# A change to a kernel

A Trainium2 kernel in raw Bass. Each change is traced through the code before it is run; then its result is given, and at the end why.

## The inputs

From the reference program:

~~~python
D_MODEL = 1024
BATCH = 1
SEQ = 512
DEPTH = 1
DEC_BATCH = 1
DEC_SEQ = 256
PAST_LEN = 128
DIL_PAIRS = ((128, 1), (512, 4), (2048, 16))
N_DIL_GROUPS = 3
A_HEADS_PER_GROUP = 4
A_HEADS = N_DIL_GROUPS * A_HEADS_PER_GROUP
A_HEAD_DIM = 64
A_QKV = A_HEADS * A_HEAD_DIM
A_OUT = A_HEADS_PER_GROUP * A_HEAD_DIM
Q_BLOCK = 128
NEG_INF = -1e30
N_REL_BUCKETS = 32
REL_MAX_DISTANCE = 1024
GLA_HEADS = 4
GLA_K_WIDTH = D_MODEL // 2
GLA_V_WIDTH = D_MODEL
GLA_DK = GLA_K_WIDTH // GLA_HEADS
GLA_DV = GLA_V_WIDTH // GLA_HEADS
GATE_RANK = 16
GATE_TAU = 16.0
GLA_CHUNK = 64
N_GROUPS = 4
EXPERTS_PER_GROUP = 8
N_EXPERTS = N_GROUPS * EXPERTS_PER_GROUP
EXPERT_FF = 256
TOP_K_INNER = 2
EPS = 1e-6
SPLITS = (A_QKV, A_QKV, A_QKV, GLA_K_WIDTH, GLA_K_WIDTH, GLA_V_WIDTH, GLA_V_WIDTH, GATE_RANK, GATE_RANK, D_MODEL, D_MODEL)
IN_WIDTH = sum(SPLITS)
kernel_name = 'hybrid_dilated_gla_hmoe_encoder'
_drawn_inputs = setup_inputs
def setup_inputs(seed: int = 0) -> dict:
    key = jax.random.key(seed)
    ks = jax.random.split(key, 24)
    nrm = lambda k, shape, s: jax.random.normal(k, shape, jnp.float32) * s
    L = DEPTH
    return {
        'x_prompt': nrm(ks[0], (BATCH, SEQ, D_MODEL), 1.0),
        'x_sample': nrm(ks[1], (DEC_BATCH, DEC_SEQ, D_MODEL), 1.0),
        'norm_mix': 1.0 + nrm(ks[2], (L, D_MODEL), 0.02),
        'w_in': nrm(ks[3], (L, D_MODEL, IN_WIDTH), D_MODEL ** -0.5),
        'rel_bias': nrm(ks[4], (N_REL_BUCKETS, A_HEADS), 0.5),
        'w_gate_f': nrm(ks[5], (L, GATE_RANK, GLA_K_WIDTH), GATE_RANK ** -0.5),
        'b_gate_f': nrm(ks[6], (L, GLA_K_WIDTH), 0.1),
        'w_gate_b': nrm(ks[7], (L, GATE_RANK, GLA_K_WIDTH), GATE_RANK ** -0.5),
        'b_gate_b': nrm(ks[8], (L, GLA_K_WIDTH), 0.1),
        'gla_norm': 1.0 + nrm(ks[9], (L, GLA_DV), 0.02),
        'w_proj_a': nrm(ks[10], (L, A_OUT, D_MODEL), A_OUT ** -0.5),
        'w_proj_b': nrm(ks[11], (L, GLA_V_WIDTH, D_MODEL), GLA_V_WIDTH ** -0.5),
        'w_out': nrm(ks[12], (L, D_MODEL, D_MODEL), D_MODEL ** -0.5),
        'norm_moe': 1.0 + nrm(ks[13], (L, D_MODEL), 0.02),
        'w_router_group': nrm(ks[14], (L, D_MODEL, N_GROUPS), D_MODEL ** -0.5),
        'b_router_group': nrm(ks[15], (L, N_GROUPS), 0.01),
        'w_router_expert': nrm(ks[16], (L, D_MODEL, N_EXPERTS), D_MODEL ** -0.5),
        'b_router_expert': nrm(ks[17], (L, N_EXPERTS), 0.01),
        'w_exp_gate': nrm(ks[18], (L, N_EXPERTS, D_MODEL, EXPERT_FF), D_MODEL ** -0.5),
        'w_exp_up': nrm(ks[19], (L, N_EXPERTS, D_MODEL, EXPERT_FF), D_MODEL ** -0.5),
        'w_exp_down': nrm(ks[20], (L, N_EXPERTS, EXPERT_FF, D_MODEL), EXPERT_FF ** -0.5),
        'norm_final': 1.0 + nrm(ks[21], (D_MODEL,), 0.02),
    }
def setup_inputs(seed=0):
    import zlib
    import numpy as np
    out = dict(_drawn_inputs(seed))
    spreads = {}
    factors = {'gla_norm': 3.179,
     'b_router_group': 53.866,
     'b_router_expert': 10.261,
     'norm_final': 7.541}
    for name, (base, spread) in spreads.items():
        noise = np.random.default_rng([zlib.crc32(name.encode()), seed]).standard_normal(out[name].shape)
        drawn = base * np.exp(spread * noise) if base else spread * noise
        out[name] = __import__('jax').numpy.asarray(drawn.astype(out[name].dtype))
    for name, factor in factors.items():
        out[name] = (out[name] * factor).astype(out[name].dtype)
    return out
~~~

## The kernel

This version passes the check below. Parts that the changes do not touch are left out, as marked.

~~~python
from contextlib import ExitStack
import concourse.bass as bass
from concourse import mybir
F32, F32R, I32, U32 = mybir.dt.float32, mybir.dt.float32r, mybir.dt.int32, mybir.dt.uint32
ALU = mybir.AluOpType
ACT = mybir.ActivationFunctionType
AX = mybir.AxisListType
P = 128
D = 1024
KD = D // P
S_PROMPT, S_SAMPLE = 512, 256
T = S_PROMPT + S_SAMPLE
NT = T // P
HALF = T // 2
SEQS = ((0, S_PROMPT // P), (S_PROMPT // P, S_SAMPLE // P))
# ... lines 16 to 20 left out
DK, DV = 128, 256
# ... lines 22 to 24 left out
NE, NGRP, EPG, FF = 32, 4, 8, 256
NR = NGRP + NE
WRING = 3
OVER = 11
SLOTS = NE + OVER
EVEN = SLOTS + SLOTS % 2
# ... lines 31 to 41 left out
BANKS = 8
GW = 256
# ... lines 44 to 53 left out
    def __init__(self, kind=None, a=None, b=None, d=None, dest=None, first=None, g=None, h=None, half=None,
                 heads=None, i=None, k=None, ktiles=None, lo=None, n=None, nc=None, q=None, s=None, t=None,
                 u=None, width=None):
        self.kind, self.a, self.b, self.d, self.dest, self.first, self.g = kind, a, b, d, dest, first, g
        self.h, self.half, self.heads, self.i, self.k, self.ktiles, self.lo = h, half, heads, i, k, ktiles, lo
        self.n, self.nc, self.q, self.s, self.t, self.u, self.width = n, nc, q, s, t, u, width
        self.job = self.sc = self.pt = self.pv = self.hi = self.prev = self.seq = None
        self.which = {"kind": kind, "a": a, "d": d, "dest": dest, "first": first, "h": h, "i": i, "s": s}
# ... lines 62 to 84 left out
    glist = groups()
    gnum = {g: n for n, g in enumerate(glist)}
# ... lines 87 to 93 left out
        elif name in ("qkb", "ma", "pa", "mb", "pb"):
# ... lines 95 to 100 left out
        elif name in ("v", "vb", "og", "out"):
# ... lines 102 to 114 left out
    steps.append(S(kind="w", g=1))
# ... lines 116 to 118 left out
        for first, n in SEQS:
# ... lines 120 to 164 left out
        for first, n in SEQS:
# ... lines 166 to 180 left out
    steps.append(S(kind="gstat"))
# ... lines 182 to 205 left out
        if s.kind in ("ws", "ts"):
            s.job = jobs.new("act" if s.dest[0] in act_evacuates else "dve")
            last_of_group[s.g] = s.job
        elif s.kind in ("vec", "pv", "z", "kot", "h2T"):
            s.job = jobs.new("act")
        elif s.kind in ("hT", "sc", "oaT", "state", "intra", "o", "obT", "router", "rank", "table"):
# ... lines 212 to 222 left out
        if s.kind in ("hT", "oaT", "obT"):
# ... lines 224 to 238 left out
def build(nc, A, outs):
    steps, glist, gnum, units, jobs, last_of_group = plan()
# ... lines 241 to 247 left out
    with ctx:
        BASE = 16512
        KB = 1024
        def at(name, shape, dtype, kb):
            off = BASE + int(kb * KB)
            size = 4
            for x in shape[1:]:
                size *= x
            assert off + size <= 229344, (name, off + size)
            return nc.alloc_sbuf_tensor_at(name, shape, dtype, offset=off)
        small = [0]
        def const(name, shape, dtype=F32):
            t = at(name, shape, dtype, small[0] / KB)
            size = 4
            for x in shape[1:]:
                size *= x
            small[0] += -(-size // 32) * 32
            assert small[0] <= 8 * KB, small[0]
            return t
        ident = const("ident", [P, P])
        mask_f = const("mask_f", [P, P], I32)
        mask_b = const("mask_b", [P, P], I32)
# ... lines 270 to 276 stand in the diff
        nmx = const("nmx", [P, NT, NG, AH])
        wgrp = const("wgrp", [P, NT, NG, AH])
        cm = const("cm", [P, NT, AH])
        cden = const("cden", [P, NT, AH])
# ... lines 281 to 310 left out
        vb = at("vb", [P, NT, DV], F32, 154)
# ... lines 312 to 329 left out
        x1 = at("x1", [P, NT, D], F32, 140)
        junk2 = at("junk2", [P, D], F32, 164)
        h2 = at("h2", [P, NT, D], F32, 168)
        g_moe = at("g_moe", [P, D], F32, 192)
        h2T = at("h2T", [P, 2, KD, P], F32, 196)
        wr = at("wr", [P, KD, NR], F32, 204)
        r_bias = at("r_bias", [P, NR], F32, 205.5)
        route_kb = [136.0]
        def route(name, shape, dtype=F32):
            t = at(name, shape, dtype, route_kb[0])
            size = 4
            for x in shape[1:]:
                size *= x
            route_kb[0] += -(-size // 32) * 32 / KB
            return t
# ... lines 345 to 358 stand in the diff
        top_at = route("top_at", [P, NT, 8], U32)
        top2 = route("top2", [P, NT, 8])
        top2_at = route("top2_at", [P, NT, 8], U32)
# ... lines 362 to 369 left out
        before = route("before", [P, NT + 1, NE])
# ... lines 371 to 376 left out
        pos_i = route("pos_i", [P, NT, 2], I32)
# ... lines 378 to 380 left out
        tab = route("tab", [P, SLOTS])
        tab0 = route("tab0", [P, SLOTS])
        over_cmp = route("over_cmp", [1, OVER, NE])
        over_f = route("over_f", [1, OVER + 1])
        assert route_kb[0] <= 203.8125, route_kb
        row_hot = at("row_hot", [P, 2 * NT, P], F32R, 172)
        slot_hot = at("slot_hot", [P, 2 * NT, EVEN], F32R, 178)
# ... lines 388 to 398 stand in the diff
        m_xT_lo = at("m_xT_lo", [P, 2, KD, P], F32R, 180)
        m_a = at("m_a", [P, 2, FF], F32, 188)
        m_sil = at("m_sil", [P, 2, FF], F32, 190)
# ... lines 402 to 404 left out
        y_pair = at("y_pair", [P, NT, 2, D], F32, 8)
        y_fin = at("y_fin", [P, NT, D], F32, 56)
        junk3 = at("junk3", [P, D], F32, 80)
        psum = [ctx.enter_context(nc.psum_tensor(f"bank{b}", [P, 512], F32)) for b in range(BANKS)]
        bank = lambda job: psum[job % BANKS]
        vec_d = nc.dram_tensor("vec_d", (NV * AH, VEC), F32, kind="Internal").ap()
# ... lines 411 to 417 stand in the diff
        rel_in, gmix_in, small_in, gate_in, ggla_in, moe_in = (
            sem("rel_in"), sem("gmix_in"), sem("small_in"), sem("gate_in"), sem("ggla_in"), sem("moe_in"))
        raw_in = [sem("raw_in0"), sem("raw_in1")]
        wg_in = sem("wg_in")
        vec_out, rep_out, table_in = sem("vec_out"), sem("rep_out"), sem("table_in")
        consts = sem("consts")
        mm = sem("mm")
        act_evac, dve_evac = sem("act_evac"), sem("dve_evac")
# ... lines 426 to 434 left out
        gla_sq, gvar, gstd_done, ob_done = sem("gla_sq"), sem("gvar"), sem("gstd_done"), sem("ob_done")
        mhi_done, mlo_done = sem("mhi_done"), sem("mlo_done")
        x1_in = [sem(f"x1_in{i}") for i in range(NT)]
        sq2, var2, std2, h2_done, h2_out = sem("sq2"), sem("var2"), sem("std2"), sem("h2_done"), sem("h2_out")
        act_chain, dve_chain, pool_chain, pe_chain = sem("act_chain"), sem("dve_chain"), sem("pool_chain"), sem("pe_chain")
        rconst, route_neg, route_exp, route_neg2, route_exp2 = (
# ... lines 441 to 455 stand in the diff
        out_done = sem("out_done")
        B_XT, B_GU, B_AT, B_Y = (0, 1), (2, 3), (4, 7), (5, 6)
        LOOPED = 4
        FIRST, TURN = 2, 2 * WRING
# ... lines 460 to 469 left out
        def later(r, u, n):
            return (r + n) % WRING, u + (r + n) // WRING
        def ahead(e, n):
            return not isinstance(e, int) or e + n < NE
        def first(e):
            return isinstance(e, int) and e == 0
# ... lines 476 to 483 left out
        def need(who, eng, s, value):
            if seen.get((eng, s.name), 0) < value:
                seen[eng, s.name] = value
                who.wait_ge(s, value)
# ... lines 488 to 495 left out
        def by_class(dst, src, half):
            parts = []
# ... lines 498 to 505 left out
        def class_tokens(x, s):
            first, n = SEQS[0] if s.i < SEQS[1][0] else SEQS[1]
            ks = slice(KD // 2 * s.half, KD // 2 * (s.half + 1))
# ... lines 509 to 522 left out
        def group_parts(g):
# ... lines 524 to 533 left out
            src = {"pa": A["w_proj_a"], "pb": A["w_proj_b"], "out": A["w_out"]}[name][0]
# ... lines 535 to 537 left out
        for g in range(len(glist)):
            total[g % 2] += 16 * len(group_parts(g))
            raw_value[g] = total[g % 2]
# ... lines 541 to 548 stand in the diff
        @block.sync
        def _(sp):
            E_ = "sp"
            sp.dma_start(onehot[:, :, :], A["const_buckets"].rearrange("b (a n) -> b a n", a=NV)).then_inc(rel_in, 16)
            sp.dma_start(relx[0:NBK, :], A["rel_bias"]).then_inc(rel_in, 16)
# ... lines 554 to 572 left out
            for s in steps:
                if s.kind == "w":
                    for g in (0, 1) if s.g == 0 else (s.g + 1,) if s.g + 1 < len(glist) else ():
                        if g >= 2:
                            need(sp, E_, wlo_done, g - 1)
                        for src, kb, c0, n in group_parts(g):
                            sp.dma_start(raw[:, g % 2, 0:kb, c0:c0 + n],
                                         src.rearrange("(k p) n -> p k n", p=P)).then_inc(raw_in[g % 2], 16)
                    if s.g == 0:
# ... lines 582 to 593 stand in the diff
                    need(sp, E_, probs, last.n + 1)
                    evac_done(sp, E_, last.pv)
                    first, n = SEQS[0] if s.i < SEQS[1][0] else SEQS[1]
# ... lines 597 to 599 left out
                    back = {(2, 0): 1, (2, NT - 1): 2}.get((a, s.i))
                    if back:
                        sp.wait_ge(att_out[back - 1], 16 * NT)
                        sp.dma_start(o_att[:, :, back, :],
                                     bass.AP(att_d.tensor, (back - 1) * T * ROW, [[ROW, P], [P * ROW, NT], [1, ROW]]))\
                          .then_inc(att_in[back - 1], 16)
                if s.kind == "ts" and s.dest == ("out", 0) and s.i == 0:
                    evac_done(sp, E_, last_pb)
# ... lines 608 to 649 stand in the diff
                sp.dma_start(out[0, r * P:(r + 1) * P, :], y_fin[:, i, :]).then_inc(out_done, 16)
            sp.wait_ge(out_done, 16 * NT)
        @block.gpsimd
        def _(pool):
            E_ = "pool"
            def link(ins):
                counts["pool"] += 1
                ins.then_inc(pool_chain, 1)
                pool.wait_ge(pool_chain, counts["pool"])
# ... lines 659 to 665 stand in the diff
            link(pool.memset(mask_f[:, :], 1))
            link(pool.memset(mask_b[:, :], 1))
            link(pool.affine_select(out=mask_f[:, :], in_=mask_f[:, :], compare_op=ALU.is_ge, fill=0,
                                    base=0, pattern=[[1, P]], channel_multiplier=-1))
            link(pool.affine_select(out=mask_b[:, :], in_=mask_b[:, :], compare_op=ALU.is_ge, fill=0,
                                    base=-1, pattern=[[-1, P]], channel_multiplier=1))
# ... lines 672 to 678 left out
            for s in steps:
# ... lines 680 to 719 left out
                elif s.kind == "norm2" and s.i == 0:
# ... lines 721 to 724 left out
                    link(pool.memset(earlier[:, :], 1.0))
                    link(pool.affine_select(out=earlier[:, :], in_=earlier[:, :], compare_op=ALU.is_ge, fill=0.0,
# ... lines 727 to 739 stand in the diff
                need(pool, E_, w_lo_done[x], e + 1)
            evac_done(pool, E_, find(kind="table")[0].job)
# ... lines 742 to 793 stand in the diff
            def mark(ins):
                counts["act"] += 1
                ins.then_inc(act_chain, 1)
# ... lines 797 to 803 stand in the diff
            for s in steps:
                k = s.kind
# ... lines 806 to 826 left out
                elif k in ("hT", "oaT", "obT"):
                    need(act, E_, mm, s.job + 1)
                    if k == "hT":
                        out, src = hT_hi[:, 4 * s.half:4 * s.half + 4, s.i * P:(s.i + 1) * P], bank(s.job)[:, :]
                    elif k == "oaT":
                        out, src = oaT_hi[:, :, s.i * P:(s.i + 1) * P], bank(s.job)[:, 0:2 * P]
                    else:
                        out, src = obT_hi[:, 2 * s.h:2 * s.h + 2, s.i * P:(s.i + 1) * P], bank(s.job)[:, 0:2 * P]
                    act.activation(out, src.rearrange("p (k t) -> p k t", t=P), ACT.Copy).then_inc(hi_done, 1)
                elif k in ("ws", "ts") and jobs.by[s.job] == "act":
# ... lines 837 to 839 left out
                    if k == "ws":
                        src, tok = b_[:, 0:HALF], slice(s.s * HALF, (s.s + 1) * HALF)
# ... lines 842 to 943 left out
                elif k == "norm2":
# ... lines 945 to 949 left out
                    act.activation(std[:, i:i + 1], rstd[:, i:i + 1], ACT.Sqrt).then_inc(std2, 1)
                elif k == "h2T":
                    need(act, E_, mm, s.job + 1)
                    act.activation(h2T[:, s.i % 2, 4 * s.half:4 * s.half + 4, :],
                                   bank(s.job)[:, :].rearrange("p (k t) -> p k t", t=P), ACT.Copy).then_inc(act_evac, 1)
# ... lines 955 to 968 stand in the diff
                if not (isinstance(e, int) and e < ring):
                    act.wait_ge(gu_mm, e + (1 - ring))
# ... lines 971 to 974 left out
            def silu(e, p, ring):
                act.wait_ge(gu_mm, e + 1)
                if not (isinstance(e, int) and e < ring):
                    act.wait_ge(a_done, e + (1 - ring))
                act.activation(m_sil[:, p, :], psum[B_GU[p]][:, 0:FF], ACT.Silu).then_inc(silu_done, 1)
            def hi_a(e, p, ring):
                act.wait_ge(at_mm, e + 1)
                if not (isinstance(e, int) and e < ring):
# ... lines 983 to 1007 stand in the diff
                act.activation(junk3[:, :], x1[:, i, :], ACT.Square, accum_out=ss[:, i:i + 1]).then_inc(sq3, 1)
                act.wait_ge(sq3, i + 1)
                act.activation(std[:, i:i + 1], ss[:, i:i + 1], ACT.Sqrt, scale=1.0 / D, bias=eps[:, 0:1]).then_inc(std3, 1)
        @block.tensor
        def _(pe):
# ... lines 1013 to 1016 left out
            def product3(out, pairs, split=None):
                n = len(pairs)
                for j, (l_hi, l_lo, r_hi, r_lo) in enumerate(pairs):
                    if split is not None:
                        need(pe, E_, split, j + 1)
                    pe.matmul(out, l_hi, r_hi, start=j == 0, stop=False)
                    pe.matmul(out, l_hi, r_lo, start=False, stop=False)
                    ins = pe.matmul(out, l_lo, r_hi, start=False, stop=j == n - 1)
                return ins
            for s in steps:
# ... lines 1027 to 1133 left out
                elif k == "o":
# ... lines 1135 to 1139 left out
                    parts = []
# ... lines 1141 to 1177 left out
            def xt(e, p, k):
                pe.wait_ge(x_gathered[p], k * 16 + 16)
                if not (isinstance(e, int) and e == 0):
                    pe.wait_ge(xt_lo, e)
                for c in range(KD):
# ... lines 1183 to 1198 stand in the diff
                    pe.wait_ge(at_lo, e + (1 - ring))
                for c in range(2):
                    ins = pe.transpose(psum[B_AT[p]][:, c * P:(c + 1) * P], m_a[:, p, c * P:(c + 1) * P], ident[:, :])
                ins.then_inc(at_mm, 1)
            def down(e, p, r):
# ... lines 1204 to 1207 left out
                for half in range(2):
                    cols = slice(half * 512, (half + 1) * 512)
                    ins = product3(psum[B_Y[half]][:, :],
                                   [(m_aT_hi[:, p, j, :], m_aT_lo[:, p, j, :], m_hi["down"][:, p, j, cols],
                                     m_lo["down"][:, r, j, cols]) for j in range(2)])
                ins.then_inc(y_mm, 1)
            need(pe, E_, dve_evac, jobs.count["dve"])
# ... lines 1215 to 1232 stand in the diff
        @block.vector
        def _(dve):
            E_ = "dve"
            def mark(ins):
                counts["dve"] += 1
                ins.then_inc(dve_chain, 1)
            def settle():
                need(dve, E_, dve_chain, counts["dve"])
            def link(ins):
                mark(ins)
                settle()
            wide = lambda x, n: x.rearrange("p (i o) -> p i o", o=1).broadcast_to([P, NT, n])
            for s in steps:
# ... lines 1246 to 1334 left out
                elif k == "comb":
# ... lines 1336 to 1341 left out
                    for a in range(NG):
                        ins = dve.tensor_tensor(mx[:, :, a, :], mx[:, :, a, :], cm[:, :, :], ALU.subtract)
# ... lines 1344 to 1415 left out
                elif k == "norm2":
                    i = s.i
                    need(dve, E_, sq2, i + 1)
                    dve.tensor_scalar(rstd[:, i:i + 1], ss[:, i:i + 1], 1.0 / D, EPS, ALU.mult, ALU.add).then_inc(var2, 1)
# ... lines 1420 to 1427 stand in the diff
                    i = s.i
                    if i == 0:
                        link(dve.memset(l_grp[:, :, :], -3e38))
                    mark(dve.tensor_tensor(l_grp[:, i, 0:NGRP], b_[:, 0:NGRP], r_bias[:, 0:NGRP], ALU.add))
                    dve.tensor_tensor(l_exp[:, i, :], b_[:, NGRP:NR], r_bias[:, NGRP:NR], ALU.add).then_inc(dve_evac, 1)
                elif k == "route":
# ... lines 1434 to 1466 left out
                    for i in range(NT):
                        ins = dve.tensor_tensor(before[:, i + 1, :], before[:, i, :], both[:, i, :], ALU.add)
# ... lines 1469 to 1483 left out
                elif k == "place":
# ... lines 1485 to 1498 left out
                    link(dve.scalar_tensor_tensor(both[:, :, :], it, float(P), both[:, :, :], ALU.mult, ALU.add))
                    for j in range(2):
# ... lines 1501 to 1507 stand in the diff
                    link(dve.tensor_scalar(slot_f[:, :, :], slot_f[:, :, :], 1.0 / P, None, ALU.mult))
                    need(dve, E_, h2_out, 16 * NT)
                    need(dve, E_, mm, find(kind="h2T")[-1].job + 1)
                    pairs = lambda x, n: x[:, :, :].rearrange("p i (j o) -> p (i j) o", o=1).broadcast_to([P, 2 * NT, n])
                    row = lambda n: iota_row[:, 0:n].rearrange("p (o n) -> p o n", o=1).broadcast_to([P, 2 * NT, n])
# ... lines 1513 to 1520 stand in the diff
                                           iota_row[0:1, 0:OVER].rearrange("p (n o) -> p n o", o=1).broadcast_to([1, OVER, NE]),
                                           ALU.is_le))
                    link(dve.tensor_reduce(over_f[:, 0:OVER], over_cmp[:, :, :], AX.X, ALU.add))
                    link(dve.tensor_scalar(over_f[:, 0:OVER], over_f[:, 0:OVER], float(NE - 1), None, ALU.min))
                    link(dve.tensor_copy(over_f[:, OVER:OVER + 1], over_end[0:1, NE - 1:NE]))
                    dve.tensor_copy(over_row[:, :], over_f[:, :]).then_inc(over_done, 1)
                elif k == "table":
# ... lines 1528 to 1534 stand in the diff
                                  ALU.subtract).then_inc(w_lo_done[x], 1)
            def lo_x(e, p):
                dve.wait_ge(xt_hi, e + 1)
                for half in range(2):
                    ins = dve.tensor_tensor(m_xT_lo[:, p, 4 * half:4 * half + 4, :],
# ... lines 1540 to 1542 left out
            def gated(e, p, ring):
                dve.wait_ge(silu_done, e + 1)
                if not (isinstance(e, int) and e < ring):
                    dve.wait_ge(at_mm, e + (1 - ring))
                dve.tensor_tensor(m_a[:, p, :], m_sil[:, p, :], psum[B_GU[p]][:, FF:2 * FF], ALU.mult).then_inc(a_done, 1)
            def lo_a(e, p):
# ... lines 1549 to 1584 stand in the diff
                    i = step
                    dve.wait_ge(pair_in[i], 32)
                    for j in range(2):
                        ins = dve.scalar_tensor_tensor(x1[:, i, :], y_pair[:, i, j, :], pair_w[:, i, j:j + 1], x1[:, i, :],
# ... lines 1589 to 1623 left out
def kernel(**inputs):
# ... lines 1625 to 1630 left out
    A = {name: nc.dram_tensor(f"in_{name}", a.shape, mybir.dt.from_np(a.dtype), kind="ExternalInput").ap()
# ... lines 1632 to 1637 left out
~~~

## The check

Each version is built for the chip and then run in the instruction-level simulator with its race detector on. The run must end, and the outputs must be finite and agree with the reference within bounds. A version can fail by a data race, a semaphore race, a deadlock, NaN or inf, wrong values, a read of memory that it has not written, or a refusal by the build. The simulator fills memory that was never written with NaN and refuses most reads of bytes that still belong to an earlier tile.

## Change 1, to the kernel above

~~~diff
--- before.py
+++ after.py
@@ -270,7 +270,6 @@
         scan_mask = const("scan_mask", [P, T])
         gate_bias = const("gate_bias", [P, 2, GH])
         eps = const("eps", [P, 1])
-        zeros = const("zeros", [P, P])
         ss = const("ss", [P, NT])
         std = const("std", [P, NT])
         rstd = const("rstd", [P, NT])
@@ -345,14 +344,15 @@
         earlier = route("earlier", [P, P])
         ones = route("ones", [P, P])
         iota_row = route("iota_row", [P, P])
-        iota_tok = route("iota_tok", [P, NT])
+        iota_pair = route("iota_pair", [P, NT, 2])
         l_grp = route("l_grp", [P, NT, 8])
         l_exp = route("l_exp", [P, NT, NE])
-        slot_idx = route("slot_idx", [P, SLOTS], I32)
-        pair_idx = route("pair_idx", [P, NT, 2], I32)
+        slot_x = route("slot_x", [P, SLOTS], I32)
+        slot_y = route("slot_y", [P, SLOTS], I32)
         pair_w = route("pair_w", [P, NT, 2])
         over_row = route("over_row", [1, OVER + 1], I32)
         x_idx = route("x_idx", [P, 2], I32)
+        y_idx = route("y_idx", [P, 2], I32)
         assert route_kb[0] <= 140
         route_kb[0] = 196.0
         top = route("top", [P, NT, 8])
@@ -388,11 +388,19 @@
         slot_is = at("slot_is", [P, 2 * NT, EVEN], F32, 181)
         kinds = ("gate", "up", "down")
         m_raw, m_hi, m_lo = {}, {}, {}
-        for n, x in enumerate(kinds):
-            shape = [2, D] if x == "down" else [KD, FF]
-            m_raw[x] = at(f"raw_{x}", [P, WRING] + shape, F32, 8 + 24 * n)
-            m_lo[x] = at(f"lo_{x}", [P, WRING] + shape, F32R, 8 + 24 * n)
-            m_hi[x] = at(f"hi_{x}", [P, 2] + shape, F32R, 80 + 16 * n)
+        gu_raw = at("raw_gu", [P, WRING, 2, KD, FF], F32, 8)
+        gu_lo = at("lo_gu", [P, WRING, 2, KD, FF], F32R, 8)
+        gu_hi = at("hi_gu", [P, 2, 2, KD, FF], F32R, 80)
+        for n, x in enumerate(("gate", "up")):
+            m_raw[x], m_lo[x], m_hi[x] = gu_raw[:, :, n], gu_lo[:, :, n], gu_hi[:, :, n]
+        m_raw["down"] = at("raw_down", [P, WRING, 2, D], F32, 56)[:, :]
+        m_lo["down"] = at("lo_down", [P, WRING, 2, D], F32R, 56)[:, :]
+        m_hi["down"] = at("hi_down", [P, 2, 2, D], F32R, 112)[:, :]
+        HALF = KD // 2
+        parts = ("front", "back", "down")
+        for n, x in enumerate(("front", "back")):
+            ks = slice(n * HALF, (n + 1) * HALF)
+            m_raw[x], m_lo[x], m_hi[x] = gu_raw[:, :, :, ks], gu_lo[:, :, :, ks], gu_hi[:, :, :, ks]
         m_x = at("m_x", [P, 2, D], F32, 128)
         m_y = at("m_y", [P, 2, D], F32, 164)
         m_xT_hi = at("m_xT_hi", [P, 2, KD, P], F32R, 172)
@@ -411,7 +419,7 @@
         rep_d = nc.dram_tensor("rep_d", (NV * AH * P, VEC), F32, kind="Internal").ap()
         att_d = nc.dram_tensor("att_d", (2 * T, ROW), F32, kind="Internal").ap()
         h2_d = nc.dram_tensor("h2_d", (T, D), F32, kind="Internal").ap()
-        y_d = nc.dram_tensor("y_d", (SLOTS * P, D), F32, kind="Internal").ap()
+        y_d = nc.dram_tensor("y_d", (2 * T, D), F32, kind="Internal").ap()
         def sem(name):
             return ctx.enter_context(nc.semaphore(name))
         x_in = [sem(f"x_in{i}") for i in range(NT)]
@@ -441,15 +449,16 @@
             sem("rconst"), sem("route_neg"), sem("route_exp"), sem("route_neg2"), sem("route_exp2"))
         hot_done, place_done, over_done = sem("hot_done"), sem("place_done"), sem("over_done")
         w_arrived = {x: [sem(f"arrived_{x}{r}") for r in range(WRING)] for x in kinds}
-        w_hi_done = {x: sem(f"hi_{x}_done") for x in kinds}
-        w_lo_done = {x: sem(f"lo_{x}_done") for x in kinds}
+        w_hi_done = {x: sem(f"hi_{x}_done") for x in parts}
+        w_lo_done = {x: sem(f"lo_{x}_done") for x in parts}
         x_copied, x_gathered = sem("x_copied"), [sem("x_gathered0"), sem("x_gathered1")]
         xt_mm, xt_hi, xt_lo = sem("xt_mm"), sem("xt_hi"), sem("xt_lo")
         gu_mm, silu_done, a_done = sem("gu_mm"), sem("silu_done"), sem("a_done")
         at_mm, at_hi, at_lo = sem("at_mm"), sem("at_hi"), sem("at_lo")
         y_mm, y_done = sem("y_mm"), sem("y_done")
         y_out = [sem("y_out0"), sem("y_out1")]
-        results_in, zero_out = sem("results_in"), sem("zero_out")
+        results_in, y_copied = sem("results_in"), sem("y_copied")
+        x_ready, y_ready = sem("x_ready"), sem("y_ready")
         gfin_in = sem("gfin_in")
         pair_in = [sem(f"pair_in{i}") for i in range(NT)]
         sum_done, sq3, std3, fin_done = sem("sum_done"), sem("sq3"), sem("std3"), sem("fin_done")
@@ -541,8 +550,6 @@
         def group_shape(g):
             name, _ = glist[g]
             return (2 if name == "pa" else KD), (2 * RANK if name == "gate" else GW)
-        ZERO_FROM = gnum["vb", 0]
-        assert ZERO_FROM + OVER < len(glist)
         def dve_splits(g):
             return g == 0 or glist[g - 1][0] == "pa"
         block = ctx.enter_context(nc.Block())
@@ -582,12 +589,6 @@
                         replicate_vectors()
                     elif s.g == 2:
                         bias_tables()
-                    elif ZERO_FROM <= s.g < ZERO_FROM + OVER:
-                        need(sp, E_, consts, 2)
-                        x = NE + s.g - ZERO_FROM
-                        sp.dma_start(y_d[x * P:(x + 1) * P, :].rearrange("p (c n) -> p c n", n=P),
-                                     zeros[:, :].rearrange("p (a n) -> p a n", a=1)
-                                     .broadcast_to([P, KD, P])).then_inc(zero_out, 16)
                 if s.kind == "natural":
                     a = s.a
                     last = [u for u in units if u.a == a and u.i == s.i][-1]
@@ -608,42 +609,42 @@
                     for i in range(NT):
                         sp.dma_start(x1[:, i, :], x_rows(i)).then_inc(x1_in[i], 16)
                     sp.dma_start(g_moe[:, :], bcast(A["norm_moe"], D)).then_inc(moe_in, 16)
-                    sp.dma_start(wr[:, :, 0:NGRP], A["w_router_group"][0].rearrange("(k p) n -> p k n", p=P)).then_inc(moe_in, 16)
-                    sp.dma_start(wr[:, :, NGRP:NR], A["w_router_expert"][0].rearrange("(k p) n -> p k n", p=P)).then_inc(moe_in, 16)
+                    sp.dma_start(wr[:, :, 0:NGRP], A["w_router_group"][0].rearrange("(p k) n -> p k n", p=P)).then_inc(moe_in, 16)
+                    sp.dma_start(wr[:, :, NGRP:NR], A["w_router_expert"][0].rearrange("(p k) n -> p k n", p=P)).then_inc(moe_in, 16)
                     sp.dma_start(r_bias[:, 0:NGRP], bcast(A["b_router_group"], NGRP)).then_inc(moe_in, 16)
                     sp.dma_start(r_bias[:, NGRP:NR], bcast(A["b_router_expert"], NE)).then_inc(moe_in, 16)
-            src = {"gate": A["w_exp_gate"][0].rearrange("e (k p) n -> p e k n", p=P),
-                   "up": A["w_exp_up"][0].rearrange("e (k p) n -> p e k n", p=P),
+            src = {"gate": A["w_exp_gate"][0].rearrange("e (p k) n -> p e k n", p=P),
+                   "up": A["w_exp_up"][0].rearrange("e (p k) n -> p e k n", p=P),
                    "down": A["w_exp_down"][0].rearrange("e (k p) n -> p e k n", p=P)}
-            y_rows = y_d.rearrange("(s p) n -> p s n", p=P)
-            def load(expert, e, r):
-                for x in kinds:
+            def load(which, expert, e, r):
+                for x in which:
                     if not (isinstance(e, int) and e < WRING):
                         sp.wait_ge(y_mm if x == "down" else gu_mm, e - WRING + 1 if r is not None else e)
                     slot = r or 0
                     sp.dma_start(m_raw[x][:, slot], src[x][:, bass.ds(expert, 1), :, :].rearrange("p e k n -> p (e k) n"))\
                       .then_inc(w_arrived[x][slot], 16)
-            def store(e, p):
-                sp.wait_ge(y_done, e + 1)
-                sp.dma_start(y_rows[:, bass.ds(e, 1), :].rearrange("p s n -> p (s n)"), m_y[:, p, :]).then_inc(y_out[p], 16)
             need(sp, E_, mm, last_out + 1)
-            for e in range(WRING):
-                load(e, e, e)
-                if e == 0:
-                    sp.wait_ge(h2_out, 16 * NT)
+            load(kinds, 0, 0, 0)
+            sp.wait_ge(h2_out, 16 * NT)
+            load(kinds, 1, 1, 1)
+            load(kinds[0:2], 2, 2, 2)
             sp.wait_ge(mm, len(jobs.by))
             sp.wait_ge(over_done, 1)
             sp.dma_start(g_fin[:, :], bcast(A["norm_final"], D)).then_inc(gfin_in, 16)
             def tile(e, p, k, r, u):
                 if ahead(e, WRING):
-                    load(e + WRING, e + WRING, r)
-                store(e, p)
+                    load(kinds[0:2], e + WRING, e + WRING, r)
+                if ahead(e, WRING - 1):
+                    load(kinds[2:3], e + WRING - 1, e + WRING - 1, later(r, u, WRING - 1)[0])
             first_tiles(sp.Fori, tile)
             def beyond_tile(e, j, k, u):
                 expert = sp.value_load(over_row[0:1, bass.ds(j, 1)], min_val=0, max_val=NE - 1)
-                load(expert, e, None)
-                store(e, 0)
+                load(kinds, expert, e, None)
             beyond(sp, beyond_tile)
+            sp.wait_ge(results_in, 1)
+            for i in range(NT):
+                for j in range(2):
+                    sp.dma_start(y_pair[:, i, j, :], y_d[j * T + i * P:j * T + (i + 1) * P, :]).then_inc(pair_in[i], 16)
             for i in range(NT):
                 sp.wait_ge(fin_done, i + 1)
                 out, r = (outs[0], i) if i < S_PROMPT // P else (outs[1], i - S_PROMPT // P)
@@ -659,7 +660,6 @@
             pool.memset(relx[NBK:NBK + 1, :], 1.0).then_inc(consts, 1)
             pool.wait_ge(consts, 1)
             link(pool.memset(eps[:, :], EPS))
-            link(pool.memset(zeros[:, :], 0.0))
             link(pool.memset(ident[:, :], 0.0))
             link(pool.affine_select(out=ident[:, :], in_=ident[:, :], compare_op=ALU.not_equal, fill=1.0,
                                     base=0, pattern=[[-1, P]], channel_multiplier=1))
@@ -727,13 +727,13 @@
                                             base=-1, pattern=[[1, P]], channel_multiplier=-1))
                     link(pool.iota(iota_row[:, :], pattern=[[1, P]], base=0, channel_multiplier=0,
                                    allow_small_or_imprecise_dtypes=True))
-                    pool.iota(iota_tok[:, :], pattern=[[P, NT]], base=1, channel_multiplier=1,
+                    pool.iota(iota_pair[:, :, :], pattern=[[P, NT], [T, 2]], base=1, channel_multiplier=1,
                               allow_small_or_imprecise_dtypes=True).then_inc(rconst, 1)
                     pool.wait_ge(rconst, 1)
                 elif s.kind == "h2T" and s.half == 0:
                     need(pool, E_, h2_done, s.i + 1)
                     pool.dma_start(h2_d[s.i * P:(s.i + 1) * P, :], h2[:, s.i, :]).then_inc(h2_out, 16)
-            for e, x in ((0, "gate"), (0, "up"), (0, "down"), (1, "gate")):
+            for e, x in ((0, "front"), (0, "back"), (0, "down"), (1, "front")):
                 need(pool, E_, w_hi_done[x], e + 1)
                 pool.tensor_tensor(m_lo[x][:, e], m_raw[x][:, e], m_hi[x][:, e].bitcast(F32),
                                    ALU.subtract).then_inc(w_lo_done[x], 1)
@@ -742,52 +742,40 @@
             def take_idx(e, p, ring):
                 if not (isinstance(e, int) and e < ring):
                     pool.wait_ge(xt_mm, e + (1 - ring))
-                pool.tensor_copy(x_idx[:, p:p + 1], slot_idx[:, bass.ds(e, 1)]).then_inc(x_copied, 1)
-            def lo_gate(e, p, r, copied):
-                pool.wait_ge(w_hi_done["gate"], e + 1)
-                pool.wait_ge(x_copied, copied)
-                pool.tensor_tensor(m_lo["gate"][:, r], m_raw["gate"][:, r], m_hi["gate"][:, p].bitcast(F32),
-                                   ALU.subtract).then_inc(w_lo_done["gate"], 1)
+                pool.tensor_copy(x_idx[:, p:p + 1], slot_x[:, bass.ds(e, 1)]).then_inc(x_copied, 1)
+                pool.wait_ge(x_copied, e + 1)
+                pool.sem_inc(x_ready, 1)
             def gather(p):
                 pool.indirect_dma_start(m_x[:, p, :], None, h2_d,
                                         bass.IndirectOffsetOnAxis(ap=x_idx[:, p:p + 1].bitcast(U32), axis=0),
                                         bounds_check=T - 1, oob_is_err=False).then_inc(x_gathered[p], 16)
+            def scatter(e, p, k):
+                if not (isinstance(k, int) and k == 0):
+                    pool.wait_ge(y_out[p], k * 16)
+                pool.tensor_copy(y_idx[:, p:p + 1], slot_y[:, bass.ds(e, 1)]).then_inc(y_copied, 1)
+                pool.wait_ge(y_copied, e + 1)
+                pool.wait_ge(y_done, e + 1)
+                pool.sem_inc(y_ready, 1)
+                pool.indirect_dma_start(y_d, bass.IndirectOffsetOnAxis(ap=y_idx[:, p:p + 1].bitcast(U32), axis=0),
+                                        m_y[:, p, :], None, bounds_check=2 * T - 1, oob_is_err=False).then_inc(y_out[p], 16)
             pool.wait_ge(h2_out, 16 * NT)
-            pool.wait_ge(zero_out, 16 * OVER)
-            take_idx(0, 0, 2)
-            pool.wait_ge(x_copied, 1)
-            gather(0)
-            take_idx(1, 1, 2)
-            pool.wait_ge(x_copied, 2)
-            gather(1)
-            take_idx(2, 0, 2)
-            pool.wait_ge(x_copied, 3)
-            gather(0)
+            for e in range(3):
+                take_idx(e, e % 2, 2)
+                gather(e % 2)
             def tile(e, p, k, r, u):
                 if ahead(e, 3):
-                    pool.wait_ge(w_lo_done["gate"], e + 2)
                     take_idx(e + 3, 1 - p, 2)
-                if ahead(e, 2):
-                    lo_gate(e + 2, p, later(r, u, 2)[0], e + 4 if ahead(e, 3) else NE)
-                if ahead(e, 3):
                     gather(1 - p)
+                scatter(e, p, k)
             first_tiles(pool.Fori, tile)
             def beyond_tile(e, j, k, u):
-                pool.wait_ge(w_lo_done["gate"], e)
                 take_idx(e, 0, 1)
-                lo_gate(e, 0, 0, e + 1)
                 gather(0)
+                scatter(e, 0, k)
             n_over = beyond(pool, beyond_tile)
             pool.wait_ge(y_out[0], (n_over + NE // 2) * 16)
             pool.wait_ge(y_out[1], NE // 2 * 16)
             pool.sem_inc(results_in, 1)
-            pool.wait_ge(results_in, 1)
-            pool.wait_ge(place_done, 1)
-            for i in range(NT):
-                for j in range(2):
-                    pool.indirect_dma_start(y_pair[:, i, j, :], None, y_d,
-                                            bass.IndirectOffsetOnAxis(ap=pair_idx[:, i, j:j + 1].bitcast(U32), axis=0),
-                                            bounds_check=SLOTS * P - 1, oob_is_err=False).then_inc(pair_in[i], 16)
         @block.scalar
         def _(act):
             E_ = "act"
@@ -797,7 +785,8 @@
             def settle():
                 need(act, E_, act_chain, counts["act"])
             def hi_weights(x, e, p, ring, r, u):
-                act.wait_ge(w_arrived[x][r], u * 16 + 16)
+                for loaded in kinds[0:2] if x == "front" else kinds[2:3] if x == "down" else ():
+                    act.wait_ge(w_arrived[loaded][r], u * 16 + 16)
                 if not (isinstance(e, int) and e < ring):
                     act.wait_ge(y_mm if x == "down" else gu_mm, e + (1 - ring))
                 act.activation(m_hi[x][:, p], m_raw[x][:, r], ACT.Copy).then_inc(w_hi_done[x], 1)
@@ -955,14 +944,14 @@
                 elif k == "route":
                     need(act, E_, mm, last_out + 1)
                     need(act, E_, mlo_done, KD)
-                    hi_weights("gate", 0, 0, 2, 0, 0)
-                    hi_weights("up", 0, 0, 2, 0, 0)
+                    hi_weights("front", 0, 0, 2, 0, 0)
+                    hi_weights("back", 0, 0, 2, 0, 0)
                     need(act, E_, route_neg, 1)
                     act.activation(ex[:, :, :], ex[:, :, :], ACT.Exp).then_inc(route_exp, 1)
                     hi_weights("down", 0, 0, 2, 0, 0)
                     need(act, E_, route_neg2, 1)
                     act.activation(ratio[:, :], ratio[:, :], ACT.Exp).then_inc(route_exp2, 1)
-                    for x in kinds:
+                    for x in parts:
                         hi_weights(x, 1, 1, 2, 1, 0)
             def hi_x(e, p, ring):
                 act.wait_ge(xt_mm, e + 1)
@@ -983,25 +972,37 @@
                     act.wait_ge(y_mm, e + (1 - ring))
                 act.activation(m_aT_hi[:, p, :, :], psum[B_AT[p]][:, 0:2 * P].rearrange("p (k t) -> p k t", t=P), ACT.Copy)\
                    .then_inc(at_hi, 1)
+            def result(e, p, k):
+                act.wait_ge(y_mm, e + 1)
+                if not (isinstance(k, int) and k == 0):
+                    act.wait_ge(y_out[p], k * 16)
+                for half in range(2):
+                    ins = act.activation(m_y[:, p, half * 512:(half + 1) * 512], psum[B_Y[half]][:, :], ACT.Copy)
+                ins.then_inc(y_done, 1)
             hi_x(0, 0, 2)
             hi_x(1, 1, 2)
             def tile(e, p, k, r, u):
                 silu(e, p, 2)
                 if ahead(e, 2):
-                    hi_weights("gate", e + 2, p, 2, *later(r, u, 2))
-                    hi_weights("up", e + 2, p, 2, *later(r, u, 2))
+                    hi_weights("front", e + 2, p, 2, *later(r, u, 2))
+                if not first(e):
+                    result(e - 1, 1 - p, k - (1 - p))
+                if ahead(e, 2):
+                    hi_weights("back", e + 2, p, 2, *later(r, u, 2))
                 hi_a(e, p, 2)
                 if ahead(e, 2):
                     hi_x(e + 2, p, 2)
                 if ahead(e, 1) and not first(e):
                     hi_weights("down", e + 1, 1 - p, 2, *later(r, u, 1))
             first_tiles(act.Fori, tile)
+            result(NE - 1, 1, NE // 2 - 1)
             def beyond_tile(e, j, k, u):
-                for x in kinds:
+                for x in parts:
                     hi_weights(x, e, 0, 1, 0, u)
                 hi_x(e, 0, 1)
                 silu(e, 0, 1)
                 hi_a(e, 0, 1)
+                result(e, 0, k)
             beyond(act, beyond_tile)
             for i in range(NT):
                 act.wait_ge(sum_done, i + 1)
@@ -1183,16 +1184,19 @@
                     ins = pe.transpose(psum[B_XT[c // 4]][:, (c % 4) * P:(c % 4 + 1) * P], m_x[:, p, c * P:(c + 1) * P],
                                        ident[:, :])
                 ins.then_inc(xt_mm, 1)
-            def gate_up(e, p, r, ring):
-                pe.wait_ge(xt_lo, e + 1)
-                if not (isinstance(e, int) and e < ring):
-                    pe.wait_ge(a_done, e + (1 - ring))
-                for n, x in enumerate(("gate", "up")):
-                    pe.wait_ge(w_lo_done[x], e + 1)
-                    ins = product3(psum[B_GU[p]][:, n * FF:(n + 1) * FF],
-                                   [(m_xT_hi[:, p, j, :], m_xT_lo[:, p, j, :], m_hi[x][:, p, j, :], m_lo[x][:, r, j, :])
-                                    for j in range(KD)])
-                ins.then_inc(gu_mm, 1)
+            def gate_up(x, e, p, r, ring):
+                if x == "front":
+                    pe.wait_ge(xt_lo, e + 1)
+                    if not (isinstance(e, int) and e < ring):
+                        pe.wait_ge(a_done, e + (1 - ring))
+                pe.wait_ge(w_lo_done[x], e + 1)
+                out = psum[B_GU[p]][:, :].rearrange("p (x n) -> p x n", n=FF)
+                for j in range(HALF) if x == "front" else range(HALF, KD):
+                    pe.matmul(out, m_xT_hi[:, p, j, :], gu_hi[:, p, :, j, :], start=j == 0, stop=False)
+                    pe.matmul(out, m_xT_lo[:, p, j, :], gu_hi[:, p, :, j, :], start=False, stop=False)
+                    ins = pe.matmul(out, m_xT_hi[:, p, j, :], gu_lo[:, r, :, j, :], start=False, stop=j == KD - 1)
+                if x == "back":
+                    ins.then_inc(gu_mm, 1)
             def aT(e, p, ring):
                 pe.wait_ge(a_done, e + 1)
                 if not (isinstance(e, int) and e < ring):
@@ -1215,18 +1219,22 @@
             need(pe, E_, act_evac, jobs.count["act"])
             xt(0, 0, 0)
             xt(1, 1, 0)
-            gate_up(0, 0, 0, 2)
+            gate_up("front", 0, 0, 0, 2)
+            gate_up("back", 0, 0, 0, 2)
             def tile(e, p, k, r, u):
                 if ahead(e, 1):
-                    gate_up(e + 1, 1 - p, later(r, u, 1)[0], 2)
+                    gate_up("front", e + 1, 1 - p, later(r, u, 1)[0], 2)
                 aT(e, p, 2)
                 if ahead(e, 2):
                     xt(e + 2, p, k + 1)
+                if ahead(e, 1):
+                    gate_up("back", e + 1, 1 - p, later(r, u, 1)[0], 2)
                 down(e, p, r)
             first_tiles(pe.Fori, tile)
             def beyond_tile(e, j, k, u):
                 xt(e, 0, k)
-                gate_up(e, 0, 0, 1)
+                gate_up("front", e, 0, 0, 1)
+                gate_up("back", e, 0, 0, 1)
                 aT(e, 0, 1)
                 down(e, 0, 0)
             beyond(pe, beyond_tile)
@@ -1420,8 +1428,9 @@
                     need(dve, E_, std2, i + 1)
                     link(dve.reciprocal(rstd[:, i:i + 1], std[:, i:i + 1]))
                     need(dve, E_, moe_in, 5 * 16)
-                    dve.scalar_tensor_tensor(h2[:, i, :], x1[:, i, :], rstd[:, i:i + 1], g_moe[:, :],
-                                             ALU.mult, ALU.mult).then_inc(h2_done, 1)
+                    by_row = lambda x: x.rearrange("p (q k) -> p q k", k=KD)
+                    dve.scalar_tensor_tensor(h2[:, i, :].rearrange("p (k q) -> p q k", k=KD), by_row(x1[:, i, :]),
+                                             rstd[:, i:i + 1], by_row(g_moe[:, :]), ALU.mult, ALU.mult).then_inc(h2_done, 1)
                 elif k == "router":
                     need(dve, E_, mm, s.job + 1)
                     need(dve, E_, moe_in, 5 * 16)
@@ -1501,7 +1510,6 @@
                         link(dve.tensor_tensor(hot[j][:, :, :], hot[j][:, :, :], both[:, :, :], ALU.mult))
                         link(dve.tensor_reduce(pos[:, :, j], hot[j][:, :, :], AX.X, ALU.add))
                     link(dve.tensor_copy(pos_i[:, :, :], pos[:, :, :]))
-                    mark(dve.tensor_copy(pair_idx[:, :, :], pos_i[:, :, :]))
                     link(dve.tensor_scalar(row_i[:, :, :], pos_i[:, :, :], P - 1, None, ALU.bitwise_and))
                     link(dve.tensor_copy(row_f[:, :, :], row_i[:, :, :]))
                     link(dve.tensor_tensor(slot_f[:, :, :], pos[:, :, :], row_f[:, :, :], ALU.subtract))
@@ -1513,8 +1521,7 @@
                     mark(dve.tensor_tensor(slot_is[:, :, :], row(EVEN), pairs(slot_f, EVEN), ALU.is_equal))
                     mark(dve.tensor_tensor(row_hot[:, :, :], row(P), pairs(row_f, P), ALU.is_equal))
                     settle()
-                    both_of = lambda x: x[:, :, :].rearrange("p (i j) n -> p i (j n)", j=2)
-                    dve.tensor_tensor(both_of(slot_hot), both_of(slot_is), wide(iota_tok[:, :], 2 * EVEN),
+                    dve.tensor_tensor(slot_hot[:, :, :], slot_is[:, :, :], pairs(iota_pair, EVEN),
                                       ALU.mult).then_inc(place_done, 1)
                     link(dve.tensor_tensor(over_cmp[:, :, :],
                                            over_end[0:1, :].rearrange("p (o n) -> p o n", o=1).broadcast_to([1, OVER, NE]),
@@ -1528,7 +1535,10 @@
                     need(dve, E_, mm, s.job + 1)
                     link(dve.tensor_scalar(tab0[:, :], b_[:, 0:SLOTS], 0.0, float(SKIP), ALU.is_equal, ALU.mult))
                     link(dve.scalar_tensor_tensor(tab[:, :], b_[:, 0:SLOTS], -1.0, tab0[:, :], ALU.add, ALU.add))
-                    dve.tensor_copy(slot_idx[:, :], tab[:, :]).then_inc(dve_evac, 1)
+                    mark(dve.tensor_copy(slot_y[:, :], tab[:, :]))
+                    link(dve.tensor_scalar(tab0[:, :], tab[:, :], float(T), float(T), ALU.is_ge, ALU.mult))
+                    link(dve.tensor_tensor(tab[:, :], tab[:, :], tab0[:, :], ALU.subtract))
+                    dve.tensor_copy(slot_x[:, :], tab[:, :]).then_inc(dve_evac, 1)
             def lo_weights(x, e, p, r):
                 dve.wait_ge(w_hi_done[x], e + 1)
                 dve.tensor_tensor(m_lo[x][:, r], m_raw[x][:, r], m_hi[x][:, p].bitcast(F32),
@@ -1549,36 +1559,29 @@
                 dve.wait_ge(at_hi, e + 1)
                 dve.tensor_tensor(m_aT_lo[:, p, :, :], psum[B_AT[p]][:, 0:2 * P].rearrange("p (k t) -> p k t", t=P),
                                   m_aT_hi[:, p, :, :].bitcast(F32), ALU.subtract).then_inc(at_lo, 1)
-            def result(e, p, k):
-                dve.wait_ge(y_mm, e + 1)
-                if not (isinstance(k, int) and k == 0):
-                    dve.wait_ge(y_out[p], k * 16)
-                for half in range(2):
-                    ins = dve.tensor_copy(m_y[:, p, half * 512:(half + 1) * 512], psum[B_Y[half]][:, :])
-                ins.then_inc(y_done, 1)
-            for x in ("up", "down"):
+            for x in ("back", "down"):
                 dve.wait_ge(w_lo_done[x], 1)
                 lo_weights(x, 1, 1, 1)
+            dve.wait_ge(w_lo_done["front"], 2)
             lo_x(0, 0)
             lo_x(1, 1)
             def tile(e, p, k, r, u):
                 gated(e, p, 2)
+                if not (isinstance(e, int) and e < FIRST):
+                    lo_weights("down", e, p, r)
                 if ahead(e, 2):
-                    lo_weights("up", e + 2, p, later(r, u, 2)[0])
+                    lo_weights("front", e + 2, p, later(r, u, 2)[0])
                 lo_a(e, p)
                 if ahead(e, 2):
                     lo_x(e + 2, p)
-                if ahead(e, 1) and not first(e):
-                    lo_weights("down", e + 1, 1 - p, later(r, u, 1)[0])
-                result(e, p, k)
+                    lo_weights("back", e + 2, p, later(r, u, 2)[0])
             first_tiles(dve.Fori, tile)
             def beyond_tile(e, j, k, u):
-                for x in ("up", "down"):
+                for x in parts:
                     lo_weights(x, e, 0, 0)
                 lo_x(e, 0)
                 gated(e, 0, 1)
                 lo_a(e, 0)
-                result(e, 0, k)
             beyond(dve, beyond_tile)
             for step in range(NT + 1):
                 if step < NT:
~~~

### Trace

1. Hunks in order:
- `zeros` leaves the constants.
- `iota_tok` becomes `iota_pair`, `slot_idx` becomes `slot_x` and `slot_y`, `pair_idx` goes, and `y_idx` comes.
- Gate and up weights share `gu_raw`, `gu_lo`, `gu_hi`, with views "front" and "back". New names in `build`: `HALF = KD // 2` and `parts`.
- `y_d` shrinks to `(2 * T, D)`.
- Semaphores: `w_hi_done` and `w_lo_done` are keyed by `parts`; `y_copied`, `x_ready`, `y_ready` arrive; `zero_out` goes.
- `ZERO_FROM` and the zeroing DMAs go.
- SP: router, gate and up weights use `(p k)`, down loads run two tiles ahead, the stores go, and SP reads of `y_d` into `y_pair` come.
- Pool: `lo_gate` goes, `scatter` comes, and the final indirect gathers go.
- ACT: `hi_weights` by part; `result` moves here from DVE.
- PE: `gate_up` splits into halves, 512 columns wide.
- DVE: `h2` is written permuted, the table makes two index sets, and `lo_weights` covers "front".

2. Space. The low route region starts at 136 KiB. In bytes: `earlier`, `ones`, `iota_row` 1536; `iota_pair` 64; `l_grp` 192; `l_exp` 768; `slot_x` and `slot_y` 384; `pair_w` 64; `over_row` 64; `x_idx` and `y_idx` 64. The sum is 3136, under the 4096 that `assert route_kb[0] <= 140` allows. The weight tiles: `gu_raw` is 3*2*8*256*4 = 49152 bytes at 8, ending at 56. Down raw is 24 KiB, ending at 80. `gu_hi` is 32 KiB, 80 to 112; down hi ends at 128, where `m_x` begins. These are the old extents.

3. Feature order. `h2[...].rearrange("p (k q) -> p q k")` is written from `by_row`, so column k*128+q holds feature q*8+k. Chunk k transposed puts feature q*8+k on partition q. `"(p k) n -> p k n"` puts row p*8+k at partition p, chunk k. Router, gate and up agree, and `m_x` gathers the same permuted rows from `h2_d`. The suspicion of a mixed order closes on those lines.

4. Table. `iota_pair` holds 128*i + 768*j + p + 1, between 1 and 1536. After the -1, `slot_y` is the row j*T + token. The final read is `y_d[j * T + i * P:...]`, the same row. `slot_x` subtracts T when the value is at least T, which gives the token; an empty slot depends on `SKIP`, whose value is left out. In order: `mark` of `slot_y`, then a `link` that settles both, then `tab` is overwritten. No hazard is left there. Each of the 1536 pairs has one slot, so `y_d` needs no zeroing.

5. Semaphores of the loop. At e=0, `result` is skipped inside the tile, and at e=1 it runs with e-1=0, p=0, k-(1-p)=0-0=0. At e=2: `result(1, 1, 0)`, no y_out wait. At e=3: `result(2, 0, 1)` waits `y_out[0] >= 16`, which scatter 0 gives. After the loop `result(31, 1, 15)` waits 240 on `y_out[1]`, and scatters 1..29 odd are 15. Pool's `scatter(e)` waits `y_done >= e + 1`, given by ACT in tile e+1, which needs `y_mm >= e + 1` and earlier work only.

Pool in tile e first takes index e+3, needing `xt_mm >= e + 2`; PE reaches xt(e+1) in tile e-1. ACT in tile 1 waits `y_mm >= 1` after front(3), and PE reaches down(0) in tile 0 after back(1), whose `lo_weights("back", 1)` DVE does before its loop. No cycle shows.

6. Weight ring. SP loads gate/up e+3 after `gu_mm >= e + 1`, and down e+2 after `y_mm >= e`: for e=1, expert 3 into slot 0 after `y_mm >= 1`. Readers of slot 0's down raw and lo are finished by then. Pool's four lo subtractions (0 front, 0 back, 0 down, 1 front) precede DVE's for (1, back) and (1, down), which wait for value 1 first; `dve.wait_ge(w_lo_done["front"], 2)` covers the last. Increment order is fixed.

7. New matmul. `out` is one bank, 2*256 = 512 fp32. The group starts only at j == 0 and stops at KD - 1. Between halves, `aT` and `xt` write other banks (4 or 7, and 0, 1), so bits in bank 2 or 3 stay. The Trainium skill's PSUM page limits `first_mm` clearing to the bank written, which closes this.

8. Names. `parts` in `build` is shadowed by local `parts = []` in `by_class`, which is harmless. `HALF` is different. Module scope has `HALF = T // 2`, 384. The diff puts `HALF = KD // 2` inside `build`, so HALF is a local of `build` throughout, equal to 4. The engine functions are nested in `build`. Is any older use inside them? Yes, in ACT:
`src, tok = b_[:, 0:HALF], slice(s.s * HALF, (s.s + 1) * HALF)`.
These functions run at `block` decoration, after the assignment, so they see 4.

9. Consequence. For a "ws" step with s.s = 0, `src` is 4 columns and `tok` is 0:4; with s.s = 1, `tok` is 4:8. Formerly these were 0:384 and 384:768. Tokens 8 to 767 of every transposed projection that ACT evacuates are not copied. At the least those destination bytes stay unwritten, NaN in the simulator, and attention scores read them.

10. Does the build get that far? The helper `by_class(dst, src, half)` takes a source and a half, and `DIL_PAIRS` has dilations 4 and 16. If the class split is 16-way, a half of 384 splits into 24 runs of 16 and a boundary at 512; a half of 4 columns does not divide by 16. A class-ordered view of a 4-column source would be refused while the instruction is being traced, as would any view that keeps the sequence boundaries. Lines 498 to 505 and the caller are left out, so this is likely rather than shown. Any left-out use of HALF in `build` above the assignment would also stop the trace, as an unbound local.

11. Weighing. The permuted features, the table, the ring and the bank group hold on the printed lines. The certain fault is the shadowed `HALF`, on every schedule. It is met first while the program is traced, if the class split of a 4-column operand does not fit, and otherwise as NaN from unwritten projection columns. Tracing precedes simulation, so a refusal by the build is forecast, with NaN as the next likeliest outcome.

Verdict before the run: the build refuses it (chance of passing: 3 in 100).

### Result

The version read memory that it had not written, or went out of bounds.

~~~text
RuntimeError: Attempt to read data for sbuf tensor qk_81 (id: 38) accessed memory that's partially uninitialized
~~~

## Trying a fix

Steps 8 and 9 found this fault. `qk_81` is likely a tile of evacuated query and key projections: `HALF = KD // 2` makes `b_[:, 0:HALF]` 4 columns instead of 384, so later reads meet unwritten bytes. Only the local name must go; the module's `HALF = T // 2` then serves every older use, and `KD // 2` serves the new ones.

~~~diff
--- before.py
+++ after.py
@@ -397,8 +397,7 @@
         m_lo["down"] = at("lo_down", [P, WRING, 2, D], F32R, 56)[:, :]
         m_hi["down"] = at("hi_down", [P, 2, 2, D], F32R, 112)[:, :]
-        HALF = KD // 2
         parts = ("front", "back", "down")
         for n, x in enumerate(("front", "back")):
-            ks = slice(n * HALF, (n + 1) * HALF)
+            ks = slice(KD // 2 * n, KD // 2 * (n + 1))
             m_raw[x], m_lo[x], m_hi[x] = gu_raw[:, :, :, ks], gu_lo[:, :, :, ks], gu_hi[:, :, :, ks]
         m_x = at("m_x", [P, 2, D], F32, 128)
@@ -1192,5 +1191,5 @@
                 pe.wait_ge(w_lo_done[x], e + 1)
                 out = psum[B_GU[p]][:, :].rearrange("p (x n) -> p x n", n=FF)
-                for j in range(HALF) if x == "front" else range(HALF, KD):
+                for j in range(KD // 2) if x == "front" else range(KD // 2, KD):
                     pe.matmul(out, m_xT_hi[:, p, j, :], gu_hi[:, p, :, j, :], start=j == 0, stop=False)
                     pe.matmul(out, m_xT_lo[:, p, j, :], gu_hi[:, p, :, j, :], start=False, stop=False)
~~~

With no assignment to `HALF` inside `build`, the evacuations cover tokens 0:384 and 384:768 again. The weight views and the two matmul halves keep their value of 4, so space and loop counts do not move. The remaining risk is a fault in the expert loop, which the first run never reached: the left-out value of `SKIP` against the new bound of 2 * T - 1, or a wait in the left-out lines of `down` and `lo_x`. The printed waits hold. Chance of passing: 85 in 100.

The patched version passed the check.

The pass confirms that the reused name was the fault and that nothing behind it fails this check; the patched version was not run on a chip. The patch cures the fault and gives up no part of the change and no overlap. All three changed places, in two hunks, ran together, so none is proven alone. That `qk_81` holds evacuated projections was a guess at left-out lines. No other printed place needs mending.

## Why change 1 failed

The deciding rule is Python's scoping: a name assigned in a function is local to it throughout, and functions nested there see that local before a module constant of the same name. The engine bodies are nested in `build`. Before the change `build` printed no assignment to HALF, so they reached the module's.

A chip would be harmed as well (not run there): by the code, most tokens of the projections that ACT evacuates in "ws" steps would never arrive, and the reader would take whatever SBUF held.

The trace in hindsight. The cause was reached in steps 8 and 9. Step 10 led to the wrong verdict. It supposed that `by_class(dst, src, half)` would be given the shortened source and refuse it, though neither the rest of its body nor its call is printed, and step 11 ranked that guess first.

The printed line `src, tok = b_[:, 0:HALF], slice(...)` builds legal slices of either width, and the short ones already leave destination bytes unwritten. The check lists "a read of memory that it has not written" as a failure of its own, so step 9 pointed to such a read. Naming NaN as the next likeliest outcome in step 11 was a second misjudgement, since the run stopped at the read; that unwritten bytes hold NaN in the simulator, as step 9 says, is true.

Step 8 named only the `parts = []` in `by_class`. PE's "o" branch has one too. It is local to that function, whose printed code reads no outer `parts`, so it is harmless as well.

Step 6 overstated an order: DVE's (1, back) waits only for Pool's (0, back), and its (1, down) only for (0, down), so Pool's (1, front) need not precede either. This is harmless, because each part has its own semaphore and DVE waits for "front" to reach 2 before it subtracts a later front.

The byte sums of step 2 and the wait values of steps 5 and 6 recount correctly. The patched version keeps those lines and passed.

To carry over. When a change assigns a name inside a function, search that whole function, with the functions nested in it, for older uses of a module name spelled the same, and recompute each slice that uses it. If the slices stay legal but shorter, forecast a read of unwritten memory ahead of a refusal by unseen code.
